# A change to a kernel

A Trainium2 kernel in Tile. Each change is traced through the code before it is run; then its result is given, and at the end why.

## The inputs

From the reference program:

~~~python
D_MODEL = 1024
BATCH = 1
SEQ = 1024
DEPTH = 1
DEC_BATCH = 1
DEC_SEQ = 32
PAST_LEN = 1024
CHUNK = 64
D_MIX = D_MODEL
D_CONV = D_MIX // 2
CONV_WIDTH = 31
CONV_BUF = CONV_WIDTH - 1
D_HGRN = D_MIX - D_CONV
HGRN_HEADS = 4
HGRN_DK = D_HGRN // HGRN_HEADS
HGRN_DV = D_HGRN // HGRN_HEADS
D_IN = 2 * D_CONV + 4 * D_HGRN
SPLITS = (D_CONV, 2 * D_CONV, 2 * D_CONV + D_HGRN, 2 * D_CONV + 2 * D_HGRN, 2 * D_CONV + 3 * D_HGRN)
N_MEM = 256
MEM_HEADS = 4
MEM_HEAD_DIM = D_MODEL // MEM_HEADS
D_FF = 2816
EPS = 1e-6
kernel_name = 'hymba_conformer_hgrn2_streaming_step'
_first_inputs = setup_inputs
~~~

The reference program's inputs, by name, type and shape:

~~~text
x_prompt: float32 [1, 1024, 1024]
x_sample: float32 [1, 32, 1024]
mem_prompt: float32 [1, 256, 1024]
state_conv: float32 [1, 1, 30, 512]
state_hgrn: float32 [1, 1, 4, 128, 128]
cache_mem_k: float32 [1, 1, 256, 4, 256]
cache_mem_v: float32 [1, 1, 256, 4, 256]
ffn1_norm: float32 [1, 1024]
ffn1_w_gate: float32 [1, 1024, 2816]
ffn1_w_up: float32 [1, 1024, 2816]
ffn1_w_down: float32 [1, 2816, 1024]
mix_norm: float32 [1, 1024]
w_in: float32 [1, 1024, 3072]
conv_dw: float32 [1, 31, 512]
conv_dw_b: float32 [1, 512]
conv_ln_g: float32 [1, 512]
conv_ln_b: float32 [1, 512]
hgrn_lb: float32 [2, 512]
hgrn_norm: float32 [1, 4, 128]
w_out: float32 [1, 1024, 1024]
mem_norm: float32 [1, 1024]
mem_wk: float32 [1, 1024, 1024]
mem_wv: float32 [1, 1024, 1024]
xattn_norm: float32 [1, 1024]
xattn_wq: float32 [1, 1024, 1024]
xattn_wo: float32 [1, 1024, 1024]
ffn2_norm: float32 [1, 1024]
ffn2_w_gate: float32 [1, 1024, 2816]
ffn2_w_up: float32 [1, 1024, 2816]
ffn2_w_down: float32 [1, 2816, 1024]
final_norm: float32 [1024]
~~~

## The kernel

This version passes the check below. Parts that the changes do not touch are left out, as marked.

~~~python
from contextlib import ExitStack
import concourse.bass as bass
import concourse.tile as tile
from concourse import mybir
from concourse.masks import make_identity
from concourse._compat import with_exitstack
F32 = mybir.dt.float32
F32R = mybir.dt.float32r
I32 = mybir.dt.int32
AF = mybir.ActivationFunctionType
ALU = mybir.AluOpType
AX = mybir.AxisListType
PSUM = bass.MemoryType.PSUM
DRAM = bass.MemoryType.DRAM
P = 128
D = 1024
KT = D // P
NP = 1024
NS = 32
T = NP + NS
DFF = 2816
NF = DFF // P
FC = 4
NH = 4
HD = 256
NM = 256
CW = 31
CB = CW - 1
DC = 512
NCT = DC // P
UX = CB + NP + CB + NS
YX = UX - CB
EPS = 1e-6
BLK = ((0, 384), (384, 384), (768, 288))
LOOK = 2
TAP_RATE = 0.9
@with_exitstack
def trunk(ctx: ExitStack, tc: tile.TileContext, a: dict, o: list):
    nc = tc.nc
    act, dve, pool, pe = nc.scalar, nc.vector, nc.gpsimd, nc.tensor
    (y_p, y_s, ncv_p, nhg_p, nmk, nmv, ncv_s, nhg_s) = o
    const = ctx.enter_context(tc.tile_pool(name="const", bufs=1))
    apool = ctx.enter_context(tc.tile_pool(name="apool", bufs=1))
    wpool = ctx.enter_context(tc.tile_pool(name="wpool", bufs=3))
    ps = ctx.enter_context(tc.tile_pool(name="ps", bufs=8, space=PSUM))
    dram = ctx.enter_context(tc.tile_pool(name="dram", bufs=1, space=DRAM))
    def bank(name):
        return ps.tile([P, 512], F32, tag="ps", name=name)
    ident = const.tile([P, P], F32, name="ident")
    make_identity(nc, ident)
    ones = const.tile([P, P], F32, name="ones")
    dve.memset(ones, 1.0)
    eps_t = const.tile([P, 1], F32, name="eps_t")
    dve.memset(eps_t, EPS)
    A = apool.tile([P, 2, KT, T], F32R, tag="A", name="A")
    r_t = const.tile([P, T], F32, name="r_t")
    def f32(ap):
        return ap.bitcast(F32)
# ... lines 59 to 61 left out
    vecs = const.tile([P, nrow], F32, name="vecs")
    dwc = const.tile([P, CW * NCT], F32, name="dwc")
    col = {}
    lb = const.tile([P, NH], F32, name="lb")
    oml = const.tile([P, NH], F32, name="oml")
    noml = const.tile([P, NH], F32, name="noml")
    def small_vectors():
        with tc.tile_pool(name="setup", bufs=1, reuse_waits="tile") as sp:
            vrow = sp.tile([nrow, P], F32, name="vrow")
# ... lines 71 to 80 left out
            drow = sp.tile([CW * NCT, P], F32, name="drow")
# ... lines 82 to 90 left out
            mx = sp.tile([P, 4], F32, name="mx")
            dd = sp.tile([P, 2, 4], F32, name="dd")
# ... lines 93 to 100 left out
            dve.tensor_scalar(oml, noml, -1.0, None, ALU.mult)
    def gcol(nm, i):
        c = col[nm] + i
        return vecs[:, c:c + 1]
    units = []
    def unit(src, d1):
        units.append((src, d1))
        return len(units) - 1
    wraw, wsplit = {}, {}
    state = {"dma": 0, "split": 0}
    def fetch():
        j = state["dma"]
        src, d1 = units[j]
        t = wpool.tile([P, 1024], F32, tag="wraw", name=f"wraw{j}")
        w = src.shape[1] * src.shape[2]
        nc.sync.dma_start(out=t[:, :w].rearrange("p (a b) -> p a b", a=d1), in_=src)
        wraw[j] = t
        state["dma"] += 1
    def advance(i):
        while state["dma"] < min(i + LOOK + 2, len(units)):
            fetch()
            if state["dma"] - state["split"] > 1:
                split()
        while state["split"] < min(i + LOOK + 1, len(units)):
            split()
    def split(into=None):
        j = state["split"]
        if j not in wraw:
            fetch()
        t = wraw.pop(j)
        d1 = units[j][1]
        if into is None:
            hi = wpool.tile([P, 1024], F32R, tag="whi", name=f"whi{j}")
            lo = wpool.tile([P, 1024], F32R, tag="wlo", name=f"wlo{j}")
        else:
            both = into.tile([P, 2, 1024], F32R, tag="A", name=f"w{j}")
            hi, lo = both[:, 0, :], both[:, 1, :]
        act.activation(hi, t, AF.Copy)
        dve.tensor_tensor(lo, t, f32(hi), ALU.subtract)
        wsplit[j] = (hi.rearrange("p (a b) -> p a b", a=d1), lo.rearrange("p (a b) -> p a b", a=d1))
        state["split"] += 1
    def mm3(outs, lh, ll, rh, rl, start, stop):
        n = len(outs)
        for b in range(n):
            pe.matmul(outs[b], lh, rh[b], start=start, stop=False)
            pe.matmul(outs[b], lh, rl[b], start=False, stop=False)
        for b in range(n):
            pe.matmul(outs[b], ll, rh[b], start=False, stop=stop)
    side = []
    def bg(gen, rate=1.0):
        job = [gen, rate, 0.0]
        side.append(job)
        return job
    def tick():
        for job in list(side):
            job[2] += job[1]
            while job[2] >= 1.0:
                job[2] -= 1.0
                try:
                    next(job[0])
                except StopIteration:
                    side.remove(job)
                    break
    def drain(job=None):
        for j in ([job] if job is not None else list(side)):
            if j in side:
                for _ in j[0]:
                    pass
                side.remove(j)
    def chain(*gens):
        for g in gens:
            yield from g
    def proj(w, mcol, rhs, ks, name, by_block=False):
        hi, lo = w
        pt = [bank(f"{name}_{b}") for b in range(3)]
        outs = [pt[b][:, :BLK[b][1]] for b in range(3)]
        for bs in ((0,), (1,), (2,)) if by_block else ((0, 1, 2),):
            for i, (kw, kx) in enumerate(ks):
                rr = [rhs(kx, b) for b in bs]
                mm3([outs[b] for b in bs], hi[:, kw, mcol:mcol + P], lo[:, kw, mcol:mcol + P],
                    [x[0] for x in rr], [x[1] for x in rr], i == 0, i == len(ks) - 1)
                tick()
        return outs
    def a_rhs(k, b):
        c0, n = BLK[b]
        return A[:, 0, k, c0:c0 + n], A[:, 1, k, c0:c0 + n]
    ALLK = [(k, k) for k in range(KT)]
    def cols(b):
        return slice(BLK[b][0], BLK[b][0] + BLK[b][1])
    def split_to(hi, lo, src, g=None):
        if g is None:
            act.activation(hi, src, AF.Copy)
            dve.tensor_tensor(lo, src, f32(hi), ALU.subtract)
        else:
            act.activation(hi, src, AF.Copy, scale=g)
            dve.scalar_tensor_tensor(lo, src, g, f32(hi), ALU.mult, ALU.subtract)
    def split_x(x, m, nm, sl=slice(0, T)):
        split_to(A[:, 0, m, sl], A[:, 1, m, sl], x[:, m, sl], gcol(nm, m))
    def sum_sq(npool, ssq, x, m, tag="sq", eng=None):
        if m == 0:
            act.activation(ssq, x[:, m, :], AF.Square)
        else:
            sq = npool.tile([P, T], F32, tag=tag, name="sq", bufs=1)
            act.activation(sq, x[:, m, :], AF.Square)
            (eng or dve).tensor_tensor(ssq, ssq, sq, ALU.add)
    def rsqrt(r, v, s):
        dve.tensor_scalar(r.bitcast(I32), v.bitcast(I32), -0.5, float(0x5F3759DF), ALU.mult, ALU.add)
        for _ in range(3):
            dve.tensor_tensor(s, r, r, ALU.mult)
            dve.scalar_tensor_tensor(s, s, -0.5, v, ALU.mult, ALU.mult)
            dve.scalar_tensor_tensor(r, s, 1.5, r, ALU.add, ALU.mult)
    def col_root(src, width, n):
        offs = [o for o in range(0, width - P + 1, P)] + ([width - P] if width % P else [])
        pc = bank("pc")
        for j, o in enumerate(offs):
            pe.matmul(pc[:, j:j + 1], src[:, o:o + P], ones[:, 0:1], start=True, stop=True)
        cv = const.tile([P, 3, 9], F32, tag="cv", name="cv", bufs=1)
        m = len(offs)
        dve.tensor_scalar(cv[:, 0, :m], pc[:, :m], 1.0 / n, EPS, ALU.mult, ALU.add)
        rsqrt(cv[:, 1, :m], cv[:, 0, :m], cv[:, 2, :m])
        return [(cv[:, 1, j:j + 1], o) for j, o in enumerate(offs)]
    def spread(cs, c0, w):
        pr = bank("pr")
        at_ = c0
        for j, (c, o) in enumerate(cs):
# ... lines 226 to 229 left out
            dg = const.tile([P, P], F32, tag="dg", name="dg", bufs=2)
# ... lines 231 to 234 left out
    def norm_root(ssq):
        cs = col_root(ssq, T, D)
        for c0, w in BLK:
            act.activation(r_t[:, c0:c0 + w], spread(cs, c0, w), AF.Copy)
    def kp(w, c0, n):
        return w[0].rearrange("(k p) n -> p k n", p=P)[:, :, c0:c0 + n]
    chunks = [(0, NF % FC)] if NF % FC else []
    while chunks[-1][0] + chunks[-1][1] < NF:
        chunks.append((chunks[-1][0] + chunks[-1][1], FC))
    def ffn_units(pre):
        plan = []
        for c0, n in chunks:
            gu = [(unit(kp(a[pre + "_w_gate"], f * P, P), KT), unit(kp(a[pre + "_w_up"], f * P, P), KT))
                  for f in range(c0, c0 + n)]
            wd = a[pre + "_w_down"][0][c0 * P:(c0 + n) * P, :].rearrange("(k p) n -> p k n", p=P)
            w = 1024 // n
            dn = [unit(wd[:, :, j * w:(j + 1) * w], n) for j in range((D + w - 1) // w)]
            plan.append((c0, n, gu, dn, w // P))
        return plan
    plan1 = ffn_units("ffn1")
    u_conv = [(unit(kp(a["w_in"], DC + c * P, P), KT), unit(kp(a["w_in"], c * P, P), KT)) for c in range(NCT)]
    HO = {"q": 2 * DC, "f": 3 * DC, "i": 4 * DC, "g": 5 * DC}
    u_head = [{kd: unit(kp(a["w_in"], HO[kd] + h * P, P), KT) for kd in "fqig"} for h in range(NH)]
    u_mem = {}
    for nm in ("mem_wk", "mem_wv"):
# ... lines 260 to 265 left out
    def q_units(h):
        u_q[h] = [unit(kp(a["xattn_wq"], h * HD + j * P, P), KT) for j in range(2)]
    def wo_units(h):
        wv = a["xattn_wo"][0][h * HD:(h + 1) * HD, :].rearrange("(k p) n -> p k n", p=P)
        u_wo[h] = [unit(wv[:, :, j * 512:(j + 1) * 512], 2) for j in range(2)]
# ... lines 271 to 278 left out
    def ffn_up(plan, ci, fp, by_block=False):
        c0, n, gu, dn, mper = plan[ci]
        h = fp.tile([P, 2, FC, T], F32R, tag="h", name="h", bufs=1)
        for j in range(n):
# ... lines 283 to 287 left out
            for b in range(3):
                w = BLK[b][1]
                t1 = fp.tile([P, 384], F32, tag="t1", name="t1", bufs=2)
                t2 = fp.tile([P, 384], F32, tag="t2", name="t2", bufs=2)
# ... lines 292 to 296 left out
        return h
    def ffn_down(plan, ci, h, x, last=None):
        c0, n, gu, dn, mper = plan[ci]
        def h_rhs(k, b):
            return h[:, 0, k, cols(b)], h[:, 1, k, cols(b)]
# ... lines 302 to 311 left out
    xd = dram.tile([KT, P, T], F32, name="xd")
    xs1 = ExitStack()
    x1p = xs1.enter_context(tc.tile_pool(name="x1p", bufs=1, side="right", reuse_waits="tile"))
    x = x1p.tile([P, KT, T], F32, name="x")
    xp0 = a["x_prompt"][0]
    xsm = a["x_sample"][0]
    with tc.tile_pool(name="xin", bufs=1, reuse_waits="tile") as xin:
        ss = xin.tile([P, 9], F32, name="ss")
        rv = xin.tile([P, 2, 9], F32, name="rv")
        dve.memset(ss, 1.0)
        junk = xin.tile([P, D], F32, name="junk")
        stage = []
        def load_x(tt):
            n = P if tt < 8 else NS
            t = xin.tile([P, D], F32, tag="xst", name="xst", bufs=5)
            nc.sync.dma_start(out=t[:n, :], in_=xp0[tt * P:(tt + 1) * P, :] if tt < 8 else xsm)
            stage.append((t, n))
# ... lines 329 to 332 left out
        for tt in range(9):
# ... lines 334 to 344 left out
            if tt % 3 == 2:
# ... lines 346 to 348 left out
                bs = slice(3 * b, 3 * b + 3)
                dve.tensor_scalar(ss[:, bs], ss[:, bs], 1.0 / D, EPS, ALU.mult, ALU.add)
                rsqrt(rv[:, 0, bs], ss[:, bs], rv[:, 1, bs])
                cs = [(rv[:, 0, 3 * b + j:3 * b + j + 1], BLK[b][0] + j * P) for j in range(3)]
                act.activation(r_t[:, cols(b)], spread(cs, *BLK[b]), AF.Copy)
    with tc.tile_pool(name="ffn1", bufs=1, reuse_waits="tile") as fp:
        ssq = fp.tile([P, T], F32, name="ssq1")
        def last1(m):
            split_x(x, m, "mix_norm")
            sum_sq(fp, ssq, x, m)
            pool.dma_start(out=xd[m], in_=x[:, m, :])
        for ci in range(len(plan1)):
            h = ffn_up(plan1, ci, fp, ci == 0)
            ffn_down(plan1, ci, h, x, last1 if ci == len(plan1) - 1 else None)
        norm_root(ssq)
    xs1.close()
    kvd = dram.tile([2, 2, P, D], F32, name="kvd")
    mixo = ExitStack()
    mo = mixo.enter_context(tc.tile_pool(name="mixo", bufs=1, reuse_waits="tile"))
    uy = mo.tile([P, NCT, UX], F32, name="uy")
    ycv = mo.tile([P, NCT, YX], F32, name="ycv")
    with tc.tile_pool(name="heads", bufs=1, reuse_waits="tile") as hp:
        def tmp(tag, bufs, name=None, dt=F32):
            return hp.tile([P, 384], dt, tag=tag, name=name or tag, bufs=bufs)
        for ct in range(NCT):
            pool.memset(uy[:, ct, 0:CB], 0.0)
        scv = hp.tile([CB, DC], F32, tag="kv", name="scv", bufs=2)
        act.dma_start(out=scv, in_=a["state_conv"][0, 0])
        m01 = hp.tile([P, 384], F32, name="m01")
        pool.memset(m01, 1.0)
        pool.memset(m01.rearrange("p (c t) -> p c t", t=64)[:, :, 0:1], 0.0)
        mf = hp.tile([P, P], F32, tag="s0", name="mf", bufs=1)
        pool.memset(mf, 1.0)
        pool.affine_select(out=mf, in_=mf, pattern=[[1, P]], compare_op=ALU.is_ge, fill=0.0, base=0,
                           channel_multiplier=-1)
        pool.memset(mf[0:64, 64:128], 0.0)
        mi = hp.tile([P, P], I32, name="mi")
        pool.tensor_copy(mi, mf)
        zS = hp.tile([P, P], F32, name="zS")
        pool.memset(zS, 0.0)
        at = [hp.tile([P, 3, P], F32, name=f"at{i}") for i in range(3)]
        for t in at:
            pool.memset(t, 0.0)
        glu_done = [False] * NCT
        def taps():
            for ct in range(NCT):
                while not glu_done[ct]:
                    yield
                for k in range(CW):
                    w = dwc[:, k * NCT + ct:k * NCT + ct + 1]
                    src = uy[:, ct, k:k + YX]
                    if k == 0:
                        dve.tensor_scalar(ycv[:, ct, :], src, w, gcol("conv_dw_b", ct), ALU.mult, ALU.add)
                    else:
                        dve.scalar_tensor_tensor(ycv[:, ct, :], src, w, ycv[:, ct, :], ALU.mult, ALU.add)
                    yield
        def layer_norm():
            YB = YX // 3
            for b in range(3):
                sl = slice(b * YB, (b + 1) * YB)
                s1 = tmp("t1", 3)[:, :YB]
                s2 = tmp("gc", 3)[:, :YB]
                dve.tensor_tensor(s1, ycv[:, 0, sl], ycv[:, 1, sl], ALU.add)
                dve.tensor_tensor(s2, ycv[:, 2, sl], ycv[:, 3, sl], ALU.add)
                dve.tensor_tensor(s1, s1, s2, ALU.add)
                yield
                pm = bank("plm")[:, :YB]
                pe.matmul(pm, ones, s1, start=True, stop=True)
                yield
                for ct in range(NCT):
                    dve.scalar_tensor_tensor(ycv[:, ct, sl], pm, -1.0 / DC, ycv[:, ct, sl], ALU.mult, ALU.add)
                    act.activation(s1 if ct == 0 else s2, ycv[:, ct, sl], AF.Square)
                    if ct:
                        dve.tensor_tensor(s1, s1, s2, ALU.add)
                    yield
                cs = col_root(s1, YB, DC)
                yield
                pr = spread(cs, 0, YB)
                yield
                for ct in range(NCT):
                    dve.tensor_tensor(ycv[:, ct, sl], ycv[:, ct, sl], pr, ALU.mult)
                yield
        def conv_out():
            for ct in range(NCT):
                act.activation(ycv[:, ct, :], ycv[:, ct, :], AF.Silu, bias=gcol("conv_ln_b", ct),
                               scale=gcol("conv_ln_g", ct))
                split_to(A[:, 0, ct, 0:NP], A[:, 1, ct, 0:NP], ycv[:, ct, 0:NP])
                split_to(A[:, 0, ct, NP:T], A[:, 1, ct, NP:T], ycv[:, ct, YX - NS:YX])
                yield
        def head_out(h):
            split_to(A[:, 0, 4 + h, :], A[:, 1, 4 + h, :], uy[:, h, 0:T])
            yield
        jtaps = bg(taps(), TAP_RATE)
        for ct in range(NCT):
            gi, vi = u_conv[ct]
            advance(gi)
            pg = proj(wsplit.pop(gi), 0, a_rhs, ALLK, "pcg")
            sgs = []
            for b in range(3):
                w = BLK[b][1]
                t = tmp("q", 3, "cg")
                dve.tensor_tensor(t[:, :w], pg[b], r_t[:, cols(b)], ALU.mult)
                act.activation(t[:, :w], t[:, :w], AF.Sigmoid)
                dve.tensor_tensor(t[:, :w], t[:, :w], r_t[:, cols(b)], ALU.mult)
                sgs.append(t)
            if ct == 0:
                for c in range(NCT):
                    psc = bank("psc")
                    pe.transpose(psc[:, :CB], scv[:, c * P:(c + 1) * P], ident[:CB, :CB])
                    dve.tensor_copy(uy[:, c, CB + NP:CB + NP + CB], psc[:, :CB])
            advance(vi)
            pv = proj(wsplit.pop(vi), 0, a_rhs, ALLK, "pcv")
            for b in range(3):
                c0, w = BLK[b]
                np_ = min(w, NP - c0)
                dve.tensor_tensor(uy[:, ct, CB + c0:CB + c0 + np_], pv[b][:, :np_], sgs[b][:, :np_], ALU.mult)
                if np_ < w:
                    dve.tensor_tensor(uy[:, ct, UX - NS:UX], pv[b][:, np_:w], sgs[b][:, np_:w], ALU.mult)
            glu_done[ct] = True
        def new_conv():
            for nm, c0, dst in (("p", CB + NP - CB, ncv_p), ("s", UX - CB, ncv_s)):
                pt = bank("pnc")
                for ct in range(NCT):
                    pe.transpose(pt[:CB, ct * P:(ct + 1) * P], uy[:, ct, c0:c0 + CB], ident)
                nb = hp.tile([CB, DC], F32, tag="kv", name="nb", bufs=2)
                act.activation(nb, pt[:CB, :], AF.Copy)
                pool.dma_start(out=dst[0, 0], in_=nb)
                yield
        drain(bg(new_conv()))
        PAIRS = [[(j * P, min(P, w - j * P)) for j in range((w + P - 1) // P)] for _, w in BLK]
        ST = {}
        def evac_f(h, pt, st):
            W = [w for _, w in BLK]
            t = [tmp("t1", 3, "ft")[:, :w] for w in W]
            k = [tmp("kd", 3)[:, :w] for w in W]
            g = [tmp("gc", 3)[:, :w] for w in W]
            e = [tmp("e", 3)[:, :w] for w in W]
            ke = [tmp("ke", 3)[:, :w] for w in W]
            el = [hp.tile([P, 6], F32, tag="el", name="el", bufs=6) for _ in W]
            for b in range(3):
                dve.tensor_tensor(t[b], pt[b], r_t[:, cols(b)], ALU.mult)
                act.activation(t[b], t[b], AF.Sigmoid)
            for b in range(3):
                dve.tensor_scalar(t[b], t[b], oml[:, h:h + 1], lb[:, h:h + 1], ALU.mult, ALU.add)
                dve.tensor_scalar(k[b], t[b], -1.0, 1.0, ALU.mult, ALU.add)
                act.activation(t[b], t[b], AF.Ln)
                dve.tensor_tensor_scan(g[b], m01[:, :W[b]], t[b], 0.0, ALU.mult, ALU.add)
            for b in range(3):
                act.activation(e[b], g[b], AF.Exp)
                act.activation(g[b], g[b], AF.Exp, scale=-1.0)
                dve.tensor_tensor(k[b], k[b], g[b], ALU.mult)
                c = W[b] // 64 * 64
                nch = c // 64
                dve.tensor_copy(el[b][:, :nch], e[b][:, :c].rearrange("p (c t) -> p c t", t=64)[:, :, 63])
                dve.tensor_tensor(ke[b][:, :c].rearrange("p (c t) -> p c t", t=64),
                                  k[b][:, :c].rearrange("p (c t) -> p c t", t=64),
                                  el[b][:, :nch].unsqueeze(2).to_broadcast([P, nch, 64]), ALU.mult)
                if c < W[b]:
                    dve.tensor_copy(el[b][:, nch:nch + 1], e[b][:, W[b] - 1:W[b]])
                    dve.tensor_scalar(ke[b][:, c:], k[b][:, c:], el[b][:, nch:nch + 1], None, ALU.mult)
            st["kd"], st["ke"], st["e"], st["el"] = k, ke, e, el
        def evac(kd, pt, st):
            out = []
            for b in range(3):
                tag = {"q": "q", "i": "v", "g": "sg"}[kd]
                t = tmp(tag, 3)[:, :BLK[b][1]]
                dve.tensor_tensor(t, pt[b], r_t[:, cols(b)], ALU.mult)
                if kd != "i":
                    act.activation(t, t, AF.Silu)
                if kd == "q":
                    dve.tensor_tensor(t, t, st["e"][b], ALU.mult)
                out.append(t)
            st[kd] = out
        def stage_a(h):
            st = ST[h]
            st["tv"], st["tk"] = [], []
            for b in range(3):
                kd, ke, qd = st["kd"][b], st["ke"][b], st["q"][b]
                pairs = PAIRS[b]
                nfull = sum(1 for _, n in pairs if n == P)
                pa = bank("pa").rearrange("p (j t) -> p j t", t=P)
                for j, (o0, n) in enumerate(pairs):
                    pe.matmul(pa[:n, j, :n], kd[:, o0:o0 + n], qd[:, o0:o0 + n], start=True, stop=True)
                dve.copy_predicated(at[b][:, :nfull, :], mi.unsqueeze(1).to_broadcast([P, nfull, P]),
                                    pa[:, :nfull, :])
                if nfull < len(pairs):
                    dve.copy_predicated(at[b][:NS, nfull, :NS], mi[:NS, :NS], pa[:NS, nfull, :NS])
                yield
                for nm, src in (("tv", st["i"][b]), ("tk", ke)):
                    pt = bank("ptk").rearrange("p (j t) -> p j t", t=P)
                    for j, (o0, n) in enumerate(pairs):
                        pe.transpose(pt[:n, j, :], src[:, o0:o0 + n], ident)
                    t = hp.tile([P, 3, P], F32, tag=nm, name=nm, bufs=3)
                    act.activation(t[:, :nfull, :], pt[:, :nfull, :], AF.Copy)
                    if nfull < len(pairs):
                        act.activation(t[:NS, nfull, :], pt[:NS, nfull, :], AF.Copy)
                    st[nm].append(t)
                yield
        def stage_b(h):
            st = ST[h]
            s0 = hp.tile([P, P], F32, tag="s0", name="s0", bufs=1)
            pool.dma_start(out=s0, in_=a["state_hgrn"][0, 0, h])
            S = zS
            late = []
            for b in range(3):
                c0, w = BLK[b]
                pairs = PAIRS[b]
                nfull = sum(1 for _, n in pairs if n == P)
                qd, el, tk, tv = st["q"][b], st["el"][b], st["tk"][b], st["tv"][b]
                po = bank("po").rearrange("p (j t) -> p j t", t=P)
                sq = hp.tile([P, 3, 4], F32, tag="st", name="st", bufs=2)
                dve.memset(sq, 1.0)
                def outs(j, n, o0, chs, states, po=po, sq=sq, qd=qd, tv=tv, b=b):
                    for ci, (q0, qn) in enumerate(chs):
                        pe.matmul(po[q0:q0 + qn, j, :], qd[:, o0 + q0:o0 + q0 + qn], states[ci],
                                  start=True, stop=False, skip_group_check=True)
                    pe.matmul(po[:n, j, :], at[b][:n, j, :n], tv[:n, j, :], start=False, stop=True,
                              skip_group_check=True)
                    sqj = hp.tile([P, P], F32, tag="sqj", name="sqj", bufs=2)
                    act.activation(sqj[:n, :], po[:n, j, :], AF.Square, accum_out=sq[:n, 0, j:j + 1])
                def finish(b=b, c0=c0, w=w, pairs=pairs, nfull=nfull, po=po, sq=sq):
                    on = hp.tile([P, 3, P], F32, tag="on", name="on", bufs=2)
                    v_, r_, u_ = (sq[:, i, :len(pairs)] for i in range(3))
                    dve.tensor_scalar(v_, v_, 1.0 / P, EPS, ALU.mult, ALU.add)
                    rsqrt(r_, v_, u_)
                    for lo_, hi_, n in ((0, nfull, P), (nfull, len(pairs), NS)):
                        if lo_ < hi_:
                            dve.tensor_tensor(on[:n, lo_:hi_, :], po[:n, lo_:hi_, :],
                                              r_[:n, lo_:hi_].unsqueeze(2).to_broadcast([n, hi_ - lo_, P]), ALU.mult)
                    py = bank("py")
                    for j, (o0, n) in enumerate(pairs):
                        pe.transpose(py[:, o0:o0 + n], on[:n, j, :], ident[:n, :n])
                    dve.scalar_tensor_tensor(uy[:, h, c0:c0 + w], py[:, :w], gcol("hgrn_norm", h), st["g"][b],
                                             ALU.mult, ALU.mult)
                for j, (o0, n) in enumerate(pairs):
                    sample = n < P
                    chs = [(0, NS)] if sample else [(0, 64), (64, 64)]
                    pk = [bank("pk")[:, :P] for _ in chs]
                    for ci, (q0, qn) in enumerate(chs):
                        pe.matmul(pk[ci], tk[q0:q0 + qn, j, :], tv[q0:q0 + qn, j, :], start=True, stop=True)
                    if sample:
                        pool.dma_start(out=nhg_p[0, 0, h], in_=S)
                        S = s0
                    states = []
                    for ci, (q0, qn) in enumerate(chs):
                        states.append(S)
                        nS = hp.tile([P, P], F32, tag="S", name="S", bufs=6)
                        c = (o0 + q0) // 64
                        dve.scalar_tensor_tensor(nS, S, el[:, c:c + 1], pk[ci], ALU.mult, ALU.add)
                        S = nS
                    if sample:
                        pool.dma_start(out=nhg_s[0, 0, h], in_=S)
                    for f in late:
                        f()
                    late = [lambda j=j, n=n, o0=o0, chs=chs, states=states, outs=outs: outs(j, n, o0, chs, states)]
                    if j == len(pairs) - 1:
                        late.append(finish)
                    yield
            for f in late:
                f()
            yield
        def mem_prep(mT, slots):
            for mt in range(2):
                mm_ = [hp.tile([P, 512], F32, tag="kv", name="mem", bufs=2) for _ in range(2)]
                ms = hp.tile([P, 6], F32, tag="ms", name="ms", bufs=2)
                for hf in range(2):
                    act.dma_start(out=mm_[hf], in_=a["mem_prompt"][0, mt * P:(mt + 1) * P, hf * 512:(hf + 1) * 512])
                for hf in range(2):
                    pq = bank("pmq")
                    act.activation(pq, mm_[hf], AF.Square, accum_out=ms[:, hf:hf + 1])
                dve.tensor_tensor(ms[:, 2:3], ms[:, 0:1], ms[:, 1:2], ALU.add)
                dve.tensor_scalar(ms[:, 3:4], ms[:, 2:3], 1.0 / D, EPS, ALU.mult, ALU.add)
                rsqrt(ms[:, 4:5], ms[:, 3:4], ms[:, 5:6])
                for hf in range(2):
                    dve.tensor_scalar(mm_[hf], mm_[hf], ms[:, 4:5], None, ALU.mult)
                yield
                for hf in range(2):
                    pt = bank("pmt")
                    for kk in range(4):
                        k = hf * 4 + kk
                        pe.transpose(pt[:, kk * P:(kk + 1) * P], mm_[hf][:, kk * P:(kk + 1) * P], ident)
                    for kk in range(4):
                        k = hf * 4 + kk
                        for part in range(2):
                            i = (mt * KT + k) * 2 + part
                            if i % 3 == 0:
                                slots.append(tmp(("e", "kd", "ke", "v")[i // 9], 3, "mT", F32R))
                            mT[part, k, mt] = slots[-1][:, (i % 3) * P:(i % 3 + 1) * P]
                        split_to(mT[0, k, mt], mT[1, k, mt], pt[:, kk * P:(kk + 1) * P], gcol("mem_norm", k))
                    yield
        mT = {}
        jb = None
        for h in range(NH):
            st = ST[h] = {}
            if h:
                jb = bg(stage_b(h - 1))
            for kd in "fqi":
                ui = u_head[h][kd]
                advance(ui)
                pt = proj(wsplit.pop(ui), 0, a_rhs, ALLK, f"ph{kd}")
                if kd == "f":
                    evac_f(h, pt, st)
                else:
                    if kd == "q" and jb is not None:
                        drain(jb)
                    evac(kd, pt, st)
                if h == NH - 1 and kd == "f":
                    drain(jtaps)
                    jln = bg(layer_norm(), 1.0)
            ja = bg(chain(stage_a(h), mem_prep(mT, [])) if h == NH - 1 else stage_a(h))
            ui = u_head[h]["g"]
            advance(ui)
            pt = proj(wsplit.pop(ui), 0, a_rhs, ALLK, "phg")
            drain(ja)
            evac("g", pt, st)
        drain(jln)
        jy = bg(chain(head_out(0), head_out(1), head_out(2), conv_out()), 0.5)
        jb = bg(chain(stage_b(NH - 1), head_out(NH - 1)))
        for ni, (nm, dst) in enumerate((("mem_wk", nmk), ("mem_wv", nmv))):
            for c in range(2):
                pk = [bank(f"pkv{mt}") for mt in range(2)]
                for q, ui in enumerate(u_mem[nm, c]):
                    advance(ui)
                    wh, wl = wsplit.pop(ui)
                    for kk in range(2):
                        k = 2 * q + kk
                        for mt in range(2):
                            lh, ll = mT[0, k, mt], mT[1, k, mt]
                            pe.matmul(pk[mt], lh, wh[:, kk, :], start=k == 0, stop=False)
                            pe.matmul(pk[mt], lh, wl[:, kk, :], start=False, stop=False)
                            pe.matmul(pk[mt], ll, wh[:, kk, :], start=False, stop=k == KT - 1)
                        tick()
                for mt in range(2):
                    kv = hp.tile([P, 512], F32, tag="kv", name="kv", bufs=2)
# ... lines 683 to 688 left out
    x2p = xs2.enter_context(tc.tile_pool(name="x2p", bufs=1, side="right", reuse_waits="tile"))
    x = x2p.tile([P, KT, T], F32, name="x2")
# ... lines 691 to 693 left out
    with tc.tile_pool(name="outp", bufs=1, reuse_waits="tile") as op:
        ssq = op.tile([P, T], F32, name="ssq2")
# ... lines 696 to 705 left out
    with tc.tile_pool(name="attn", bufs=1, reuse_waits="tile") as ap:
        Q, KV, PR, OF = {}, {}, {}, {}
        def do_q(h):
            q = Q[h] = ap.tile([P, 2, 2, T], F32R, tag="q", name="q", bufs=1)
            for j in range(2):
                ui = u_q[h][j]
                advance(ui)
                pt = proj(wsplit.pop(ui), 0, a_rhs, ALLK, "pq")
                for b in range(3):
                    w = BLK[b][1]
                    t = ap.tile([P, 384], F32, tag="t", name="t", bufs=2)[:, :w]
                    dve.tensor_tensor(t, pt[b], r_t[:, cols(b)], ALU.mult)
                    split_to(q[:, 0, j, cols(b)], q[:, 1, j, cols(b)], t)
        def load_kv(h, nm):
            if nm == "p":
                ksrc, vsrc = (kvd[i, :, :, h * HD:(h + 1) * HD].rearrange("c p d -> p c d") for i in range(2))
            else:
                ksrc, vsrc = (a[n][0, 0, :, h, :].rearrange("(c p) d -> p c d", p=P)
                              for n in ("cache_mem_k", "cache_mem_v"))
            kr = ap.tile([P, 2, HD], F32, tag="kr", name="kr", bufs=1)
            vr = ap.tile([P, 2, HD], F32, tag=f"vr{nm}", name="vr", bufs=1)
            pool.dma_start(out=kr, in_=ksrc)
            pool.dma_start(out=vr, in_=vsrc)
            return kr, vr
        def prep_kv(h, nm, kr, vr):
            kT = ap.tile([P, 2, 2, NM], F32R, tag="kT", name="kT", bufs=1)
# ... lines 732 to 739 left out
            if nm == "p":
                vT = ap.tile([P, 2, 2, HD], F32R, tag="vT", name="vT", bufs=1)
# ... lines 742 to 744 left out
        def scores(h):
# ... lines 746 to 751 left out
            pr = PR[h] = ap.tile([P, 9, NM], F32, tag="pr", name="pr", bufs=1)
            for tt in range(9):
# ... lines 754 to 764 left out
                mx = ap.tile([P, 2], F32, tag="mx", name="mx", bufs=4)
# ... lines 766 to 772 left out
        def mix_values(h):
            vT, vs, pr = KV[h]["p"][1], KV[h]["s"][1], PR[h]
            of = OF[h] = ap.tile([P, 2, 2, T], F32R, tag="q" if h == NH - 1 else "of", name="of", bufs=1)
            for b in range(3):
                c0, w = BLK[b]
                np_ = min(w, NP - c0)
                pT = ap.tile([P, 2, 2, 384], F32R, tag="pT", name="pT", bufs=1)
# ... lines 780 to 785 left out
                if np_ < w:
                    psT = ap.tile([P, 384], F32, tag="t", name="psT", bufs=2)[:, :2 * P].rearrange("p (a b) -> p a b", b=P)
# ... lines 788 to 806 left out
                yield
        def do_wo(h, last=None):
            of = OF[h]
            def o_rhs(k, b):
                return of[:, 0, k, cols(b)], of[:, 1, k, cols(b)]
# ... lines 812 to 830 left out
        ssq = ap.tile([P, T], F32, tag="pT", name="ssq3", bufs=1)
        def last_wo(m):
            split_x(x, m, "ffn2_norm")
            sum_sq(ap, ssq, x, m, "pr", pool)
        do_wo(NH - 1, last_wo)
        norm_root(ssq)
    with tc.tile_pool(name="ffn2", bufs=1, reuse_waits="tile") as fp:
        gb = fp.tile([P, D], F32, name="gb")
        for hf in range(2):
            pg = bank("pgb")
            for kk in range(4):
                dg = const.tile([P, P], F32, tag="dg", name="dg", bufs=2)
# ... lines 843 to 845 left out
        for ci in range(len(plan2) - 1):
# ... lines 847 to 855 left out
        for tt in range(9):
            t0 = tt * P if tt < 8 else T - P
            pxt = [bank("pxt") for _ in range(2)]
            xt = fp.tile([P, D], F32, tag="xt", name="xt", bufs=2)
            y = fp.tile([P, D], F32, tag="y", name="y", bufs=2)
            sc = fp.tile([P, 4], F32, tag="sc", name="sc", bufs=2)
# ... lines 862 to 885 left out
_INS = ['x_prompt', 'x_sample', 'mem_prompt', 'state_conv', 'state_hgrn', 'cache_mem_k', 'cache_mem_v',
# ... lines 887 to 890 left out
_OUTS = [(1, 1024, 1024), (1, 32, 1024), (1, 1, 30, 512), (1, 1, 4, 128, 128), (1, 1, 256, 4, 256),
         (1, 1, 256, 4, 256), (1, 1, 30, 512), (1, 1, 4, 128, 128)]
def kernel(**inputs):
# ... lines 894 to 897 left out
    arrays, args, outs = {}, {}, []
    for name in _INS:
        v = _np.ascontiguousarray(inputs[name])
        arrays[f"in_{name}"] = v
        args[name] = nc.dram_tensor(f"in_{name}", v.shape, mybir.dt.from_np(v.dtype), kind="ExternalInput").ap()
    for i, shape in enumerate(_OUTS):
        outs.append(nc.dram_tensor(f"out_{i}", shape, F32, kind="ExternalOutput").ap())
# ... lines 905 to 909 left out
~~~

## The check

Each version is built for the chip and then run in the instruction-level simulator with its race detector on. The run must end, and the outputs must be finite and agree with the reference within bounds. A version can fail by a data race, a semaphore race, a deadlock, NaN or inf, wrong values, a read of memory that it has not written, or a refusal by the build. The simulator fills memory that was never written with NaN and refuses most reads of bytes that still belong to an earlier tile. Tile gives a tile its slot at its first write; tiles of one tag take their slots in the order in which the code first writes them, while other ready work may be reordered; a deadlock over slots is found when the kernel is built.

## Change 1, to the kernel above

~~~diff
--- before.py
+++ after.py
@@ -33,7 +33,9 @@
 EPS = 1e-6
 BLK = ((0, 384), (384, 384), (768, 288))
 LOOK = 2
-TAP_RATE = 0.9
+RATE_CONV = 0.7
+RATE_HEAD = 0.85
+ORDERED = {mybir.EngineType.DVE, mybir.EngineType.PE}
 @with_exitstack
 def trunk(ctx: ExitStack, tc: tile.TileContext, a: dict, o: list):
     nc = tc.nc
@@ -367,7 +369,7 @@
     mo = mixo.enter_context(tc.tile_pool(name="mixo", bufs=1, reuse_waits="tile"))
     uy = mo.tile([P, NCT, UX], F32, name="uy")
     ycv = mo.tile([P, NCT, YX], F32, name="ycv")
-    with tc.tile_pool(name="heads", bufs=1, reuse_waits="tile") as hp:
+    with tc.tile_pool(name="heads", bufs=1, reuse_waits="tile") as hp, tc.manual_schedule(engines=ORDERED):
         def tmp(tag, bufs, name=None, dt=F32):
             return hp.tile([P, 384], dt, tag=tag, name=name or tag, bufs=bufs)
         for ct in range(NCT):
@@ -435,22 +437,29 @@
                 split_to(A[:, 0, ct, 0:NP], A[:, 1, ct, 0:NP], ycv[:, ct, 0:NP])
                 split_to(A[:, 0, ct, NP:T], A[:, 1, ct, NP:T], ycv[:, ct, YX - NS:YX])
                 yield
+        def w_of(i):
+            advance(i)
+            return wsplit.pop(i)
         def head_out(h):
             split_to(A[:, 0, 4 + h, :], A[:, 1, 4 + h, :], uy[:, h, 0:T])
             yield
-        jtaps = bg(taps(), TAP_RATE)
+        jtaps = bg(taps(), RATE_CONV)
         for ct in range(NCT):
             gi, vi = u_conv[ct]
             advance(gi)
             pg = proj(wsplit.pop(gi), 0, a_rhs, ALLK, "pcg")
-            sgs = []
-            for b in range(3):
-                w = BLK[b][1]
-                t = tmp("q", 3, "cg")
-                dve.tensor_tensor(t[:, :w], pg[b], r_t[:, cols(b)], ALU.mult)
-                act.activation(t[:, :w], t[:, :w], AF.Sigmoid)
-                dve.tensor_tensor(t[:, :w], t[:, :w], r_t[:, cols(b)], ALU.mult)
-                sgs.append(t)
+            sgs = [tmp("q", 3, "cg")[:, :w] for _, w in BLK]
+            def glu_gate(pg=pg, sgs=sgs):
+                for b in range(3):
+                    dve.tensor_tensor(sgs[b], pg[b], r_t[:, cols(b)], ALU.mult)
+                    act.activation(sgs[b], sgs[b], AF.Sigmoid)
+                yield
+                yield
+                yield
+                for b in range(3):
+                    dve.tensor_tensor(sgs[b], sgs[b], r_t[:, cols(b)], ALU.mult)
+                yield
+            jg = bg(glu_gate())
             if ct == 0:
                 for c in range(NCT):
                     psc = bank("psc")
@@ -458,6 +467,7 @@
                     dve.tensor_copy(uy[:, c, CB + NP:CB + NP + CB], psc[:, :CB])
             advance(vi)
             pv = proj(wsplit.pop(vi), 0, a_rhs, ALLK, "pcv")
+            drain(jg)
             for b in range(3):
                 c0, w = BLK[b]
                 np_ = min(w, NP - c0)
@@ -485,17 +495,26 @@
             e = [tmp("e", 3)[:, :w] for w in W]
             ke = [tmp("ke", 3)[:, :w] for w in W]
             el = [hp.tile([P, 6], F32, tag="el", name="el", bufs=6) for _ in W]
+            st["kd"], st["ke"], st["e"], st["el"] = k, ke, e, el
             for b in range(3):
                 dve.tensor_tensor(t[b], pt[b], r_t[:, cols(b)], ALU.mult)
                 act.activation(t[b], t[b], AF.Sigmoid)
+            yield
+            yield
             for b in range(3):
                 dve.tensor_scalar(t[b], t[b], oml[:, h:h + 1], lb[:, h:h + 1], ALU.mult, ALU.add)
                 dve.tensor_scalar(k[b], t[b], -1.0, 1.0, ALU.mult, ALU.add)
                 act.activation(t[b], t[b], AF.Ln)
+            yield
+            yield
+            for b in range(3):
                 dve.tensor_tensor_scan(g[b], m01[:, :W[b]], t[b], 0.0, ALU.mult, ALU.add)
             for b in range(3):
                 act.activation(e[b], g[b], AF.Exp)
                 act.activation(g[b], g[b], AF.Exp, scale=-1.0)
+            yield
+            yield
+            for b in range(3):
                 dve.tensor_tensor(k[b], k[b], g[b], ALU.mult)
                 c = W[b] // 64 * 64
                 nch = c // 64
@@ -506,7 +525,7 @@
                 if c < W[b]:
                     dve.tensor_copy(el[b][:, nch:nch + 1], e[b][:, W[b] - 1:W[b]])
                     dve.tensor_scalar(ke[b][:, c:], k[b][:, c:], el[b][:, nch:nch + 1], None, ALU.mult)
-            st["kd"], st["ke"], st["e"], st["el"] = k, ke, e, el
+            yield
         def evac(kd, pt, st):
             out = []
             for b in range(3):
@@ -523,7 +542,7 @@
             st = ST[h]
             st["tv"], st["tk"] = [], []
             for b in range(3):
-                kd, ke, qd = st["kd"][b], st["ke"][b], st["q"][b]
+                kd, qd = st["kd"][b], st["q"][b]
                 pairs = PAIRS[b]
                 nfull = sum(1 for _, n in pairs if n == P)
                 pa = bank("pa").rearrange("p (j t) -> p j t", t=P)
@@ -534,7 +553,10 @@
                 if nfull < len(pairs):
                     dve.copy_predicated(at[b][:NS, nfull, :NS], mi[:NS, :NS], pa[:NS, nfull, :NS])
                 yield
-                for nm, src in (("tv", st["i"][b]), ("tk", ke)):
+            for b in range(3):
+                pairs = PAIRS[b]
+                nfull = sum(1 for _, n in pairs if n == P)
+                for nm, src in (("tv", st["i"][b]), ("tk", st["ke"][b])):
                     pt = bank("ptk").rearrange("p (j t) -> p j t", t=P)
                     for j, (o0, n) in enumerate(pairs):
                         pe.transpose(pt[:n, j, :], src[:, o0:o0 + n], ident)
@@ -548,65 +570,74 @@
             st = ST[h]
             s0 = hp.tile([P, P], F32, tag="s0", name="s0", bufs=1)
             pool.dma_start(out=s0, in_=a["state_hgrn"][0, 0, h])
-            S = zS
-            late = []
-            for b in range(3):
+            todo = {}
+            def later(t, f):
+                todo.setdefault(t, []).insert(0, f)
+            def chain_step(b, j, o0, n, chs, cur):
+                tk, tv = st["tk"][b], st["tv"][b]
+                pk = [bank("pk")[:, :P] for _ in chs]
+                for ci, (q0, qn) in enumerate(chs):
+                    pe.matmul(pk[ci], tk[q0:q0 + qn, j, :], tv[q0:q0 + qn, j, :], start=True, stop=True)
+                if n < P:
+                    pool.dma_start(out=nhg_p[0, 0, h], in_=cur["S"])
+                    cur["S"] = s0
+                states = cur["states", b, j] = []
+                for ci, (q0, qn) in enumerate(chs):
+                    states.append(cur["S"])
+                    nS = hp.tile([P, P], F32, tag="S", name="S", bufs=6)
+                    c = (o0 + q0) // 64
+                    dve.scalar_tensor_tensor(nS, cur["S"], st["el"][b][:, c:c + 1], pk[ci], ALU.mult, ALU.add)
+                    cur["S"] = nS
+                if n < P:
+                    pool.dma_start(out=nhg_s[0, 0, h], in_=cur["S"])
+            def outs(b, j, o0, n, chs, cur):
+                if j == 0:
+                    cur["po", b] = bank("po").rearrange("p (j t) -> p j t", t=P)
+                    cur["sq", b] = hp.tile([P, 3, 4], F32, tag="st", name="st", bufs=2)
+                    dve.memset(cur["sq", b], 1.0)
+                po, sq, qd = cur["po", b], cur["sq", b], st["q"][b]
+                for ci, (q0, qn) in enumerate(chs):
+                    pe.matmul(po[q0:q0 + qn, j, :], qd[:, o0 + q0:o0 + q0 + qn], cur["states", b, j][ci],
+                              start=True, stop=False, skip_group_check=True)
+                pe.matmul(po[:n, j, :], at[b][:n, j, :n], st["tv"][b][:n, j, :], start=False, stop=True,
+                          skip_group_check=True)
+                sqj = hp.tile([P, P], F32, tag="sqj", name="sqj", bufs=2)
+                act.activation(sqj[:n, :], po[:n, j, :], AF.Square, accum_out=sq[:n, 0, j:j + 1])
+            def norm(b, pairs, cur):
+                nfull = sum(1 for _, n in pairs if n == P)
+                po, sq = cur["po", b], cur["sq", b]
+                on = cur["on", b] = hp.tile([P, 3, P], F32, tag="on", name="on", bufs=2)
+                v_, r_, u_ = (sq[:, i, :len(pairs)] for i in range(3))
+                dve.tensor_scalar(v_, v_, 1.0 / P, EPS, ALU.mult, ALU.add)
+                rsqrt(r_, v_, u_)
+                for lo_, hi_, n in ((0, nfull, P), (nfull, len(pairs), NS)):
+                    if lo_ < hi_:
+                        dve.tensor_tensor(on[:n, lo_:hi_, :], po[:n, lo_:hi_, :],
+                                          r_[:n, lo_:hi_].unsqueeze(2).to_broadcast([n, hi_ - lo_, P]), ALU.mult)
+            def back(b, pairs, cur):
+                py = cur["py", b] = bank("py")
+                for j, (o0, n) in enumerate(pairs):
+                    pe.transpose(py[:, o0:o0 + n], cur["on", b][:n, j, :], ident[:n, :n])
+            def gate(b, cur):
                 c0, w = BLK[b]
+                dve.scalar_tensor_tensor(uy[:, h, c0:c0 + w], cur["py", b][:, :w], gcol("hgrn_norm", h), st["g"][b],
+                                         ALU.mult, ALU.mult)
+            cur = {"S": zS}
+            p = 0
+            for b in range(3):
                 pairs = PAIRS[b]
-                nfull = sum(1 for _, n in pairs if n == P)
-                qd, el, tk, tv = st["q"][b], st["el"][b], st["tk"][b], st["tv"][b]
-                po = bank("po").rearrange("p (j t) -> p j t", t=P)
-                sq = hp.tile([P, 3, 4], F32, tag="st", name="st", bufs=2)
-                dve.memset(sq, 1.0)
-                def outs(j, n, o0, chs, states, po=po, sq=sq, qd=qd, tv=tv, b=b):
-                    for ci, (q0, qn) in enumerate(chs):
-                        pe.matmul(po[q0:q0 + qn, j, :], qd[:, o0 + q0:o0 + q0 + qn], states[ci],
-                                  start=True, stop=False, skip_group_check=True)
-                    pe.matmul(po[:n, j, :], at[b][:n, j, :n], tv[:n, j, :], start=False, stop=True,
-                              skip_group_check=True)
-                    sqj = hp.tile([P, P], F32, tag="sqj", name="sqj", bufs=2)
-                    act.activation(sqj[:n, :], po[:n, j, :], AF.Square, accum_out=sq[:n, 0, j:j + 1])
-                def finish(b=b, c0=c0, w=w, pairs=pairs, nfull=nfull, po=po, sq=sq):
-                    on = hp.tile([P, 3, P], F32, tag="on", name="on", bufs=2)
-                    v_, r_, u_ = (sq[:, i, :len(pairs)] for i in range(3))
-                    dve.tensor_scalar(v_, v_, 1.0 / P, EPS, ALU.mult, ALU.add)
-                    rsqrt(r_, v_, u_)
-                    for lo_, hi_, n in ((0, nfull, P), (nfull, len(pairs), NS)):
-                        if lo_ < hi_:
-                            dve.tensor_tensor(on[:n, lo_:hi_, :], po[:n, lo_:hi_, :],
-                                              r_[:n, lo_:hi_].unsqueeze(2).to_broadcast([n, hi_ - lo_, P]), ALU.mult)
-                    py = bank("py")
-                    for j, (o0, n) in enumerate(pairs):
-                        pe.transpose(py[:, o0:o0 + n], on[:n, j, :], ident[:n, :n])
-                    dve.scalar_tensor_tensor(uy[:, h, c0:c0 + w], py[:, :w], gcol("hgrn_norm", h), st["g"][b],
-                                             ALU.mult, ALU.mult)
                 for j, (o0, n) in enumerate(pairs):
-                    sample = n < P
-                    chs = [(0, NS)] if sample else [(0, 64), (64, 64)]
-                    pk = [bank("pk")[:, :P] for _ in chs]
-                    for ci, (q0, qn) in enumerate(chs):
-                        pe.matmul(pk[ci], tk[q0:q0 + qn, j, :], tv[q0:q0 + qn, j, :], start=True, stop=True)
-                    if sample:
-                        pool.dma_start(out=nhg_p[0, 0, h], in_=S)
-                        S = s0
-                    states = []
-                    for ci, (q0, qn) in enumerate(chs):
-                        states.append(S)
-                        nS = hp.tile([P, P], F32, tag="S", name="S", bufs=6)
-                        c = (o0 + q0) // 64
-                        dve.scalar_tensor_tensor(nS, S, el[:, c:c + 1], pk[ci], ALU.mult, ALU.add)
-                        S = nS
-                    if sample:
-                        pool.dma_start(out=nhg_s[0, 0, h], in_=S)
-                    for f in late:
-                        f()
-                    late = [lambda j=j, n=n, o0=o0, chs=chs, states=states, outs=outs: outs(j, n, o0, chs, states)]
-                    if j == len(pairs) - 1:
-                        late.append(finish)
-                    yield
-            for f in late:
-                f()
-            yield
+                    chs = [(0, NS)] if n < P else [(0, 64), (64, 64)]
+                    later(p, lambda b=b, j=j, o0=o0, n=n, chs=chs: chain_step(b, j, o0, n, chs, cur))
+                    later(p + 2, lambda b=b, j=j, o0=o0, n=n, chs=chs: outs(b, j, o0, n, chs, cur))
+                    p += 1
+                later(p + 2, lambda b=b, pairs=pairs: norm(b, pairs, cur))
+                later(p + 4, lambda b=b, pairs=pairs: back(b, pairs, cur))
+                later(p + 5, lambda b=b: gate(b, cur))
+            for t in range(max(todo) + 1):
+                for f in todo.get(t, []):
+                    f()
+                yield
         def mem_prep(mT, slots):
             for mt in range(2):
                 mm_ = [hp.tile([P, 512], F32, tag="kv", name="mem", bufs=2) for _ in range(2)]
@@ -638,27 +669,25 @@
                     yield
         mT = {}
         jb = None
+        jtaps[1] = RATE_HEAD
         for h in range(NH):
             st = ST[h] = {}
             if h:
                 jb = bg(stage_b(h - 1))
-            for kd in "fqi":
-                ui = u_head[h][kd]
-                advance(ui)
-                pt = proj(wsplit.pop(ui), 0, a_rhs, ALLK, f"ph{kd}")
-                if kd == "f":
-                    evac_f(h, pt, st)
-                else:
-                    if kd == "q" and jb is not None:
-                        drain(jb)
-                    evac(kd, pt, st)
-                if h == NH - 1 and kd == "f":
-                    drain(jtaps)
-                    jln = bg(layer_norm(), 1.0)
+            pt = proj(w_of(u_head[h]["f"]), 0, a_rhs, ALLK, "phf")
+            jf = bg(evac_f(h, pt, st))
+            pt = proj(w_of(u_head[h]["q"]), 0, a_rhs, ALLK, "phq")
+            drain(jf)
+            if jb is not None:
+                drain(jb)
+            evac("q", pt, st)
+            if h == NH - 1:
+                drain(jtaps)
+                jln = bg(layer_norm())
+            pt = proj(w_of(u_head[h]["i"]), 0, a_rhs, ALLK, "phi")
+            evac("i", pt, st)
             ja = bg(chain(stage_a(h), mem_prep(mT, [])) if h == NH - 1 else stage_a(h))
-            ui = u_head[h]["g"]
-            advance(ui)
-            pt = proj(wsplit.pop(ui), 0, a_rhs, ALLK, "phg")
+            pt = proj(w_of(u_head[h]["g"]), 0, a_rhs, ALLK, "phg")
             drain(ja)
             evac("g", pt, st)
         drain(jln)
~~~

### Trace

1. The hunks, in order.
- `TAP_RATE` becomes `RATE_CONV` 0.7 and `RATE_HEAD` 0.85; `ORDERED` names DVE and PE.
- The heads block gains `tc.manual_schedule(engines=ORDERED)`. By its name, DVE and PE issue in the order the code writes.
- `w_of` is `advance` plus `wsplit.pop`.
- The GLU gate becomes the job `glu_gate`; it reads `pg` (3 banks of tag "ps", bufs=8) and writes `sgs` (tag "q", 3). It is drained after `pv`.
- `evac_f` becomes a generator; the `st[...]` assignment moves to its top.
- `stage_a` splits into two loops: `pa` and `at`, then `tv` and `tk`.
- `stage_b` becomes a timetable: chain_step at p, outs at p+2, norm at p+2 after the block, back at p+4, gate at p+5. It touches tags "S" (6), "st" (2), "on" (2) and banks pk, po, py.
- In the head loop `evac_f` runs under the q projection, and `layer_norm` starts after `evac("q")`.

2. Ticks. `proj` calls `tick()` once per k, after `mm3`, so 8 ticks per projection. The three banks of a projection are first written at k=0, before its first tick. `tick` steps jobs in the order of `side`: jtaps, jb, jf.

3. GLU, ct=0: are `pg`'s banks released before PE needs them? `jg = bg(glu_gate())` only registers the job. Its first step, the three reads of `pg[b]`, is emitted at tick 1 of `pv`. Before that, PE takes four `psc` banks and three `pcv` banks. The count is 3 + 4 + 3 = 10, but each `psc` is released by its `dve.tensor_copy`, written before `pv`. The peak that cannot be released is pg 3 + pv 3 = 6 of 8.
The `sgs` slots of the previous ct are read by the `uy` products, written earlier. `drain(jg)` precedes those reads, so `sgs` is complete.

4. Taps: is `uy` still read by taps when `gate` overwrites it? Conv has 64 ticks × 0.7 = 44 steps. ct=0 waits 16 ticks (11 steps), which leaves 33 steps: 31 taps of ct 0 and 2 of ct 1. Each head adds 32 × 0.85 = 27 steps.
- Head 0 ends at 60 taps.
- `gate` for `uy[:, 0]` runs in head 1, after its 31 taps.
- `gate` for `uy[:, 1]` runs in head 2, at about 87 taps or more; 62 are needed.
- `gate` for `uy[:, 2]` first runs at step 10 of head 3, at about 114 + 8 taps; 93 are needed.
- `uy[:, 3]` is written after `drain(jtaps)`.
The program order of reads before writes holds.

5. The timetable of `stage_b`. Every block has 3 pairs, so p runs 0..8. After each inner loop p is 3, 6, 9.
- chain at t=0..8, outs at t=2..10.
- norm at 5, 8, 11; back at 7, 10, 13; gate at 8, 11, 14.
- `insert(0, f)` runs later-registered functions first. t=5: chain5, outs3, norm0. t=7: chain7, outs5, back0. t=8: chain8, outs6, norm1, gate0.
Each name is set before its read: `cur["states"]` at p before p+2, `on` at 5 before 7, `py` at 7 before 8. The last outs of block 0 is at t=4, before norm0.

6. SBUF slots in `stage_b`.
- "S", 6 slots. Chain p writes tiles 2p and 2p+1. Tile 2p is last read by outs p at t=p+2; tile 2p+1 by outs p+1 at t=p+3. At t=3, chain3 writes tiles 6 and 7. Tile 0 was released by outs0 at t=2, so tile 6 has a slot.
- Tile 7 needs a seventh slot. Tiles 1..6 are live: tile 1 is `states[0]` of pair 1, read by outs1. In `todo[3]`, outs1 was registered at p=1 and chain3 at p=3, so chain3 is inserted in front and written first.
- Does this close a cycle? The DVE write of tile 7 waits for the release of tile 1, which is the PE matmul of outs1 reading `cur["states", b, j][0]`. That matmul follows chain3's `pk` matmuls on PE. It needs `qd`, tiles 1 and 2, and `po` (written since outs0). `dve.memset(sq)` ran at t=2. None of these is behind tile 7 on DVE. PE can proceed, so this is a stall only.
- At t=5, chain5's tile 11 needs tile 5, read by outs3, which opens a new `po`. Its matmuls need a bank but no later DVE work; the memset gates only the ACT Square. This depends on the bank count.
- "st" and "on", 2 slots each: sq2 at t=8 needs sq0, released by norm0 at t=5. on2 at t=11 needs on0, released by back0 at t=7.

7. Banks during the f projection of head h≥1. Ticks 1..8 run t=0..7, with phf holding 3.
- t=5: phf 3, po0 1, pk 2, po1 1, in all 7. outs3 gets its bank, so the wait in step 6 resolves.
- t=7: phf 3, po1 1, pk 2, py0 1, in all 7; po0 was released by norm0.
At the end of the projection phf (3), po1 and py0 stay live. py0 is released only by gate0 at t=8, po1 by norm1 at t=8, and phf by the first step of `evac_f`.

8. Banks at the start of the q projection, h=1. `jf = bg(evac_f(...))` emits nothing yet. `mm3` at k=0 writes three phq banks: 3 + 1 + 1 + 3 = 8 of 8, once chain7's pk banks are released.
Tick 1 runs a tap, then jb at t=8, whose first function is chain8. With n=32, `chs = [(0, NS)]`, so `bank("pk")` asks for one bank, the ninth.
Who can release one?
- phf: `dve.tensor_tensor(t[b], pt[b], r_t...)` is emitted after jb's step, since jf follows jb in `side`.
- po1: norm1, after chain8 in `todo[8]`.
- py0: gate0, last in `todo[8]`.
- phq: `evac("q")`, later still.
All are DVE instructions written after chain8's `dve.scalar_tensor_tensor(nS, cur["S"], ..., pk[ci], ...)`. That instruction reads `pk`, so it waits for the matmul, and the matmul waits for a bank. With DVE in `ORDERED`, the releasing reads cannot move ahead of it; the Trainium skill, "PSUM — Partial Sum Buffer", states that the VectorE queue is strict FIFO. The cycle is: pk matmul, free bank, later DVE read, `nS` update, pk matmul.
The old code emitted `evac_f` before the q projection and left DVE free to be reordered, so both reliefs go with this change.

9. Remaining places. `st["q"]` and `at[b]` of head h−1 are read before `drain(jb)` ends, and `evac("q")` follows it. `stage_a` finishes `tv`, `tk` at `drain(ja)`. `evac_f` is drained before `evac("q")` reads `st["e"]`. No new operand changes engine or memory. `spread` is partly left out, so the banks of `layer_norm` are not summed.

10. Weighing. Steps 3 to 7 close, with stalls only. Step 8 finds eight banks held and a ninth requested at head 1, with every release behind the blocked DVE instruction. This holds on every schedule that keeps DVE in written order, which rests on `manual_schedule` doing what its arguments say. A deadlock over slots is found at build, before any run. The forecast is a deadlock over the "ps" banks.

Verdict before the run: it deadlocks (chance of passing: 7 in 100).

### Result

The version deadlocked.

~~~text
DeadlockException: Deadlock detected!
Tile s0_8582 (needed by I-8583, InstDMACopy from kernel.py::572) is waiting for a slot of tag 's0' (without tag= or offset=, a tile's tag is its name) of pool 'heads' (bufs=1); all of that tag's slots are held by s0_7916.
Tile mem_10003 (needed by I-10006, InstDMACopy from kernel.py::646) is waiting for a slot of tag 'kv' of pool 'heads' (bufs=2); all of that tag's slots are held by mem_9923, mem_9924.
Tile whi82_8320 (needed by I-8322, InstActivation from kernel.py::140) is waiting for a slot of tag 'whi' of pool 'wpool' (bufs=3); all of that tag's slots are held by whi79_7749, whi80_7899, whi81_8106.
Tile pk_8123 (needed by I-8124, InstMatmult from kernel.py::580) is waiting for a slot of tag 'ps' of pool 'ps' (bufs=8); all of that tag's slots are held by phf_0_7903, phf_1_7904, phf_2_7905, phq_0_8110, phq_1_8111, phq_2_8112, po_8034, py_8100.
Tile wraw85_8563 (needed by I-8564, InstDMACopy from kernel.py::118) is waiting for a slot of tag 'wraw' of pool 'wpool' (bufs=3); all of that tag's slots are held by wraw82_8104, wraw83_8318, wraw84_8412.
If the tiles on a line above must be live at the same time, raise bufs= for their tag or give some of them another tag.
  line 934, in kernel: with tile.TileContext(nc) as tc:
~~~

## Trying a fix

Step 8 found this fault: `pk_8123` is chain8's bank, and the eight holders are `phf_0_7903` to `phf_2_7905`, the three `phq`, `po_8034` (po1) and `py_8100` (py0). One repair is to write `evac_f`'s three `phf` reads ahead of chain8; the other tags' waits follow.

~~~diff
--- before.py
+++ after.py
@@ -677,4 +677,5 @@
             pt = proj(w_of(u_head[h]["f"]), 0, a_rhs, ALLK, "phf")
             jf = bg(evac_f(h, pt, st))
+            next(jf[0])
             pt = proj(w_of(u_head[h]["q"]), 0, a_rhs, ALLK, "phq")
             drain(jf)
~~~

The three `phf` reads now precede the q projection, so chain8 finds phq 3, po1 and py0, and its `pk` is the sixth bank. At t=8 to 14 the count stays at six or below. The later steps of `evac_f` still run under q. The first step needs only `t1` slots, freed by the previous head's scans. The remaining risk is `layer_norm` through the partly omitted `spread`, counted at about six banks with phg and `stage_a`. Chance of passing: 87 in 100.

The patched version passed the check.

The run confirms that one early step frees enough banks; the patched version was not run on a chip. The patch cures the fault and gives up only the deferral of `evac_f`'s first step, which DVE may still carry out while PE works on q; its later steps are still written under q. The forecast's "six or below" counts each `pk` as freed once read; were it still held when po2 opens, the count is seven. The `layer_norm` count guessed at left-out lines. `glu_gate` has the same shape but leaves two banks spare.

## Why change 1 failed

A PSUM bank returns only after its last access, so when every bank is held, only DVE reads can release one and DVE is held to written order, such a read must be written before the DVE instruction that waits on the new bank. The rule comes from the code and the message.

On a chip. The build stops while the instructions are being ordered, so no program exists and nothing reaches a chip.

The trace in hindsight. Step 8 decided it. Step 4 is false in "step 10 of head 3": `gate` first runs at t=8, the ninth tick of that head. Its "about 114 + 8 taps" holds as an estimate. Head 3 starts at 115 taps, and `jtaps` steps before `jb` in each tick, so 9 ticks at 0.85 bring the count to 123. The 93 needed are still met. Step 10 rested on `manual_schedule` keeping DVE in written order, and the deadlock bears that out. Step 6's wait on tag "S" was judged a stall; the message lists no "S" wait, and the patched version keeps that order and passes. Step 9 left the banks of `spread` unsummed, its lines being left out.

To carry over. When PSUM evacuation moves into a deferred job and DVE is held to written order, count the live banks at each new bank request, including those the next projection takes before its first tick. Where no bank would be free, check that a releasing read is written before the DVE instruction that waits on the new bank.
